# A change to a kernel

A Trainium2 kernel in raw Bass. Each change is traced through the code before it is run; then its result is given, and at the end why.

## The inputs

From the reference program:

~~~python
D_MODEL = 1024
BATCH = 1
SEQ = 512
DEPTH = 2
N_MIXERS = 2
EPS = 1e-6
NEG_INF = -1e30
HG_HEADS = 8
HG_DK = 128
HG_DV = D_MODEL // HG_HEADS
HG_CHUNK = 64
NSA_HEADS = 16
NSA_KV = 4
NSA_GROUP = NSA_HEADS // NSA_KV
NSA_HD = D_MODEL // NSA_HEADS
CMP_LEN = 32
CMP_STRIDE = 16
SEL_LEN = 64
SEL_TOPK = 16
WINDOW = 512
Q_BLOCK = 32
FORCED_SCORE = 1e4
D_FF = 2816
CONV_W = 3
DEPTH_2 = 1
D_MIX = D_MODEL
ATT_WIDTH = D_MIX // 2
POOL_WIDTH = D_MIX - ATT_WIDTH
HEAD_DIM = 64
N_HEADS = ATT_WIDTH // HEAD_DIM
IDX_HEADS = 4
IDX_DIM = 64
IDX_ROPE_DIM = 32
INDEX_TOPK = 256
POOL_WINDOWS = (2, 4, 8, 16)
N_POOL_GROUPS = len(POOL_WINDOWS)
POOL_CH = POOL_WIDTH // N_POOL_GROUPS
ROPE_THETA = 10000.0
NORM_EPS = 1e-6
Q_BLOCK_2 = 128
IN_SPLITS = (ATT_WIDTH, ATT_WIDTH, ATT_WIDTH, IDX_HEADS * IDX_DIM, IDX_DIM, IDX_HEADS, POOL_WIDTH)
IN_COLS = sum(IN_SPLITS)
_drawn_inputs = setup_inputs
def setup_inputs(seed=0):
    out = dict(first_inputs(seed))
    for name, value in second_inputs(seed + 1).items():
        if name != "x":
            out[name + "_2"] = value
    return out
def setup_inputs(seed=0):
    import zlib
    import numpy as np
    out = dict(_drawn_inputs(seed))
    spreads = {}
    factors = {'norm_mix': 4.153,
     'norm_ffn': 4.608,
     'hg_gnorm': 6.855,
     'nsa_cmp_pe': 4.018,
     'ffn_conv_b': 6.146,
     'ffn1_norm_2': 4.722,
     'mix_norm_2': 4.058,
     'q_norm_2': 8.0,
     'k_norm_2': 8.0,
     'ffn2_norm_2': 7.487,
     'pool_scale_2': 2.713}
    for name, (base, spread) in spreads.items():
        noise = np.random.default_rng([zlib.crc32(name.encode()), seed]).standard_normal(out[name].shape)
        drawn = base * np.exp(spread * noise) if base else spread * noise
        out[name] = __import__('jax').numpy.asarray(drawn.astype(out[name].dtype))
    for name, factor in factors.items():
        out[name] = (out[name] * factor).astype(out[name].dtype)
    return out
~~~

## The kernel

This version passes the check below. Parts that the changes do not touch are left out, as marked.

~~~python
import numpy as np
import concourse.bass as bass
import concourse.mybir as mybir
F32 = mybir.dt.float32
F32R = mybir.dt.float32r
I32 = mybir.dt.int32
ALU = mybir.AluOpType
ACT = mybir.ActivationFunctionType
AX = mybir.AxisListType
P = 128
S = 512
D = 1024
KD = D // P
TT = S // P
FF = 2816
KF = FF // P
EPS = 1e-6
NEG = -1e30
RAW = 4
SPL = 2
FIRST = 5
UP_GROUPS = KF // 2
# ... lines 23 to 26 left out
    cols, at = [], {}
    def put(name, a):
        a = np.asarray(a, np.float32).reshape(P, -1)
        at[name] = (sum(c.shape[1] for c in cols), a.shape[1])
# ... lines 31 to 54 left out
class Signal:
    def __init__(self, nc, name, table, found):
        self.sem, self.name, self.n = nc.alloc_semaphore(name), name, 0
        self.table, self.found = table, found
    def up(self, key, by=1):
# ... lines 60 to 62 left out
        return self.sem, by
    def more(self, key, by=16):
        self.n += by
        self.found[self.name, key] = self.n
        return self.sem, by
    def at(self, key):
        if not self.table:
            return self.sem, 1
        return self.sem, self.table[self.name, key]
class Lane:
    def __init__(self, e):
        self.e, self.passed = e, {}
    def wait_ge(self, sem, value):
        if self.passed.get(sem.name, 0) < value:
            self.e.wait_ge(sem, value)
            self.passed[sem.name] = value
SIGNALS = """
unit_multiplied vec_turned x_turned x_squares_summed mod_summed feature_sum
hg_scores hg_turned hg_states_in hg_out head_sum
dsa_scores dsa_turned dsa_out heads_turned
nsa_scores nsa_turned nsa_pair nsa_out pe_turned c_hidden c_value c_scores_by_key c_scores c_turned gates_turned index_heads index_scores pool_mixed out_turned
nsa_exp nsa_kept_act c_gate c_key_high c_kept c_exp c_probs
w_high small_act x_in h_high squared rstd act_evac hg_placed_act hg_turned_kept
head_rstd dsa_exp dsa_kept_act query_high heads_high index_kept relu
w_low mod_unit_added mod_ready small_vec vec_copied x_new scaled h_low dve_evac hg_placed hg_query hg_state head_scaled
nsa_max nsa_rec nsa_kept_vec pe_kept gates_kept c_hidden_bias c_hidden_out c_key_low c_value_kept c_zero_vec c_add c_max c_fac
dsa_max dsa_rec dsa_kept_vec head_summed
heads_low index_acc topk_max topk_out masked rotated_v tables_v pool_corrected pooled out_copied x_by_token x_by_token_kept
hid_conv hid_gated hid_low
squares_added
nsa_bias nsa_scaled key_twice c_zero c_bias c_less c_scaled
w_low_pool dsa_scaled
hg_key hg_total gated_g rotated_q rotated_k pool_step
silu hid_high
mod_rows mod_rows_kept squares_by_vector final_step hid_scaled pool_mean
first_copied up_part pool_sum feature_made
""".split()
class Kernel:
    def __init__(self, nc, io, const_at, table):
        self.nc, self.io, self.const_at = nc, io, const_at
        self.found = {}
        sem = lambda name: Signal(nc, name, table, self.found)
# ... lines 105 to 111 stand in the diff
        self.phase_landed = sem("phase_landed")
        self.pe, self.act, self.dve, self.pool, self.sp = (Lane(e) for e in (nc.tensor, nc.scalar, nc.vector, nc.gpsimd, nc.sync))
        self.vec_at, self.vec_rows = self.vectors()
        self.memory()
        self.plan()
    def __getitem__(self, name):
        return self.sig[name]
    def sb(self, name, shape, dt=F32, at=None):
        size = int(np.prod(shape[1:])) * 4
        if at is None:
            at = self.free
            self.free += (size + LINE - 1) // LINE * LINE
        assert at + size <= self.nc.sbuf_usable_end, (name, at + size)
        return self.nc.alloc_sbuf_tensor_at(name, shape, dt, offset=at)
    def memory(self):
        nc, sb = self.nc, self.sb
        self.free = (nc.sbuf_base + LINE - 1) // LINE * LINE
        self.const = sb("const", [P, self.const_at["ones"][0] + P])
        self.xT = sb("xT", [P, KD, S])
        self.h_at = self.free
        self.h_hi, self.h_lo = sb("h_hi", [P, KD, S], F32R), sb("h_lo", [P, KD, S], F32R)
        self.w_raw = [sb(f"w_raw{i}", [P, 1024]) for i in range(RAW)]
        self.w_hi = [sb(f"w_hi{i}", [P, 1024], F32R) for i in range(SPL)]
        self.w_lo = [sb(f"w_lo{i}", [P, 1024], F32R) for i in range(SPL)]
        self.m_at = self.free
        self.m_raw = [sb(f"m_raw{i}", [P, 1024]) for i in range(2)]
        self.m_acc = sb("m_acc", [P, 5, 1024])
# ... lines 139 to 142 left out
        self.ps = nc.alloc_psum_tensor("ps", [P, 8, S], F32)
        self.eps, self.lb, self.oml = self.small[:, 0:1], self.small[:, 8:16], self.small[:, 16:24]
        self.mod_rows = sb("mod_rows", [P, 1024], at=self.h_at)
        self.first = [self.m_raw[0][:, :], self.m_raw[1][:, :]] + [self.m_acc[:, k, :] for k in (2, 3, 4)]
# ... lines 147 to 152 left out
        at = ar + 81920 + 5 * 512
# ... lines 154 to 156 left out
        self.decay_at = {1: (wide[0], 0), 2: (wide[1], 0), 3: (self.m_acc[:, 4, :], 0), 4: (self.m_acc[:, 4, :], 512),
                         5: (self.m_acc[:, 4, :], 768), 6: (self.m_acc[:, 4, :], 896), 7: (self.m_acc[:, 4, :], 960)}
# ... lines 159 to 170 left out
        at = [self.m_at]
# ... lines 172 to 221 left out
        self.w_raw += [sb(f"w_raw{RAW + j}", [P, 1024], at=ar + 77824 + 4096 * j if j < 4 else m + 20480 + 4096 * (j - 4)) for j in range(MORE_RAW)]
# ... lines 223 to 228 left out
        for tag, base, sq in (("first", ar + 18432, None), ("hg", ar, None), ("ffn_a", ar, ar + 2 * KF * 2048), ("nsa", ar, None)):
# ... lines 230 to 250 left out
    def vectors(self):
        io, at, used = self.io, {}, [0] * 4
# ... lines 253 to 259 left out
        for name in ("norm_mix", "norm_ffn", "final_norm", "ffn1_norm_2", "mix_norm_2", "ffn2_norm_2"):
# ... lines 261 to 268 left out
    def plan(self):
        io, self.unit = self.io, {}
        self.units, self.loads, self.load_at, self.slot, self.slot_before, self.raw_before = [], [], {}, [], [], []
        raw_held, split_held, turn = {}, {}, {"raw": 0, "split": 0}
        self.blocks = {}
        self.mod_b = self.v["ada_b"].rearrange("p (l a k) -> p l a k", l=2, a=6)
        def load(key, pieces, slot=None):
            if slot is None:
                slot, turn["raw"] = turn["raw"], (turn["raw"] + 1) % RAW
# ... lines 278 to 281 left out
        def unit(width, fast=None, slots=SPL):
            u, slot = len(self.units), turn["split"] % slots
            turn["split"] = (slot + 1) % slots
# ... lines 285 to 303 left out
        def ffn(tag, gate_w, up_w, down_w):
            for g in range(PLAIN_GROUPS if tag in FAST else UP_GROUPS):
                pieces = both(gate_w, up_w, 2 * g)
                group((tag, g), lambda u, pieces=pieces: pieces(pairs_of(tag)[u]))
            if tag in FAST:
                for g in range(PLAIN_GROUPS, UP_GROUPS):
# ... lines 310 to 316 left out
            for half in halves_of(tag):
                for pair in range(UP_GROUPS):
                    one([(kk, slice(0, 512), down_w[(2 * pair + kk) * P:(2 * pair + kk + 1) * P, half * 512:half * 512 + 512])
# ... lines 320 to 326 left out
        ffn("ffn_a", io["ffn_w_up"][0][:, 0:FF], io["ffn_w_up"][0][:, FF:2 * FF], io["ffn_w_down"][0])
# ... lines 328 to 339 left out
        for gi, (_, c0, width) in enumerate(DSA_GROUPS):
            group(("dsa", gi), k_tiles(w, slice(c0, c0 + width)), width)
        for gi in HALVES:
            pieces = k_tiles(io["w_out_2"][0], slice(gi * 512, gi * 512 + 512))
            group(("dsa_out", gi), lambda u, pieces=pieces: pieces(OUT_PAIRS["dsa"][u]))
        ffn("ffn_d", io["ffn2_w_gate_2"][0], io["ffn2_w_up_2"][0], io["ffn2_w_down_2"][0])
    def raw_slot(self, u):
        fast = self.units[u][1]
        if fast is None:
            return self.loads[self.load_at[u]][1]
        return fast_slot(fast[1], WEIGHTS_IN.get(fast[2], PRODUCTS[fast[2]][0]))
    def raw(self, u):
        return self.w_raw[self.raw_slot(u)]
    def hi(self, u):
        return self.w_hi[self.slot[u]]
    def lo(self, u):
        return self.w_lo[self.slot[u]]
    def moving(self, feature, kt):
        if feature.startswith("t"):
            return self.feat[feature][:, kt, 0, :], self.feat[feature][:, kt, 1, :]
        kt, tok = kt + 4 * (feature[1] == "2"), slice(256 * (feature[2] == "2"), 256 * (feature[2] == "2") + 256)
        return self.h_hi[:, kt, tok], self.h_lo[:, kt, tok]
    def cb_of(self, tag, j):
        return self.gate_buf[:, j, :] if tag in FAST else self.cb[j][:, :]
    def half(self, t, width):
# ... lines 365 to 379 stand in the diff
HALVES = (1, 0)
PLAIN = {"ffn_b": "ffn_c", "ffn_c": "dsa_in", "dsa": "ffn_d"}
PLAIN_BEFORE = {h_tag: tag for tag, h_tag in PLAIN.items()}
PLAIN_SUMS = {"ffn_b": ("ffn_b", "final"), "ffn_c": ("ffn_c",), "dsa": ("dsa",)}
FAST = ("ffn_a", "ffn_b", "ffn_c", "ffn_d")
PLAIN_GROUPS = 2
MORE_RAW = 6
FAST_SPL = 3
PRODUCTS = {"p5": ("s1", "t1", "Y"), "p1": ("a11", "b11", "X"), "p7": ("s3", "t3", "Z"), "p6": ("s2", "t2", "W"),
            "p2": ("a12", "b21", "X"), "p4": ("a22", "t4", "Z"), "p3": ("s4", "b22", "Y")}
OPENING = ("p5", "p1", "p7", "p6")
WEIGHTS_IN = {"p5": "chain", "p6": "chain", "p3": "chain", "p7": "third"}
OPENS_WITH = {"chain": "a21", "third": "a11"}
LAST_READ = {"chain": "p3", "third": "p7", "a11": "p1", "a12": "p2", "a22": "p4"}
ADDED = {"p6": "a11", "p3": "a12"}
def fast_order():
    return [(g, p) for g in range(PLAIN_GROUPS, UP_GROUPS) for p in PRODUCTS]
def fast_slot(g, name):
    return ("chain", "third", "a11", "a12", "a22").index(name) + (0 if g % 2 else 5)
def sum_signal(g, name):
    return 2 * (g % 2) + (name == "third")
def fast_bank(tag, g, role):
    return up_banks(tag, g)["XYZW".index(role)]
def halves_of(tag):
    return (0, 1) if tag in ("ffn_c", "ffn_d") else HALVES
# ... lines 405 to 407 left out
    first = 4 * ((g + (tag in ("ffn_c", "ffn_d"))) % 2)
    return range(first, first + 4)
OUT_PAIRS = {"hg": (0, 1, 2, 3), "nsa": (0, 1, 2, 3), "dsa": (2, 3, 0, 1)}
# ... lines 411 to 416 left out
def norm_order(tag):
    return list(range(KD)) if tag == "first" else [4 * half + n for half in halves_of(tag) for n in range(4)]
# ... lines 419 to 431 left out
def sync_program(K):
    nc, sp = K.nc, K.sp
    def weights(n):
        key, slot, pieces = K.loads[n]
        raw_free(K, sp, key, K.raw_before[n])
        for kk, cols, src in pieces:
            two = K.w_raw[slot][:, :].rearrange("p (kk c) -> p kk c", kk=4 if type(key) is tuple else 2)
# ... lines 439 to 444 left out
                    nc.sync.dma_start(K.rows[first:first + n, tile, :], src).then_inc(*K.rows_landed.more("all"))
        if u >= FIRST:
            sp.wait_ge(*K["mod_ready"].at(("first", u - FIRST)))
        nc.sync.dma_start(K.first[u % FIRST], K.io["ada_w"][0, u % KD * P:(u % KD + 1) * P, u // KD * D:(u // KD + 1) * D]) \
            .then_inc(*K.first_landed[u % FIRST].up(u, 16))
        if u == 2 * KD - 4:
            weights(0)
    for n in range(1, len(K.loads)):
        weights(n)
    out = K.io["out"].rearrange("b (t p) d -> p (b t) d", p=P)
    for half in halves_of("ffn_d"):
        for t in range(TT):
            cols = slice(half * 512, half * 512 + 512)
            sp.wait_ge(*K["out_copied"].at((t, half)))
            nc.sync.dma_start(out[:, t:t + 1, cols], K.out_tok[:, t:t + 1, cols]).then_inc(*K.out_stored.more("all"))
    sp.wait_ge(*K.out_stored.at("all"))
def tensor_program(K):
    tensor_start(K)
    tensor_hgrn_in(K)
    tensor_hgrn_mix(K)
    tensor_out_proj(K, "hg")
    tensor_norm_rest(K, "hg", 6)
    K.pe.wait_ge(*K["x_new"].at(("hg", 7)))
    K.pe.wait_ge(*K["mod_unit_added"].at((1, 0, KD - 1)))
    tensor_mod_columns(K, (1, 0), 0, 5)
# ... lines 470 to 480 stand in the diff
    tensor_stay_busy(K, 7, 7)
    tensor_ffn(K, "ffn_b")
    tensor_ffn(K, "ffn_c")
    tensor_dsa_in(K)
    tensor_dsa_mix(K)
    tensor_ffn(K, "ffn_d")
def tensor_stay_busy(K, count, bank):
    for _ in range(count):
        K.nc.tensor.matmul(K.ps[:, bank, 0:256], K.ones, K.const[:, :], start=True, stop=True)
def tensor_start(K):
    nc, pe = K.nc, K.pe
    def turn_rows(tile):
        n = K.vec_rows[tile]
        nc.tensor.transpose(K.ps[:, 4 + tile, 0:n], K.rows[0:n, tile, :], K.ident[0:n, 0:n]) \
            .then_inc(*K["vec_turned"].up(tile))
    pe.wait_ge(*K.first_rows_landed.at("all"))
    turn_rows(0)
    pe.wait_ge(*K.x_landed.at("all"))
    for kt in range(KD):
        if kt >= 4:
            pe.wait_ge(*K["x_in"].at(kt - 4))
        for t in range(TT):
            ins = nc.tensor.transpose(K.ps[:, kt % 4, t * P:(t + 1) * P], K.xin[:, t, kt * P:(kt + 1) * P], K.ident)
        ins.then_inc(*K["x_turned"].up(kt))
    pe.wait_ge(*K.rows_landed.at("all"))
# ... lines 506 to 508 left out
    tensor_norm_rest(K, "first", 0)
    pe.wait_ge(*K["vec_copied"].at(3))
    for part in range(2):
        pe.wait_ge(*K["mod_ready"].at(("first", 8 * part + 7)))
        tensor_mod_columns(K, (0, part), part, 4 + part)
        tensor_stay_busy(K, 12 if part == 0 else 5, 7)
def tensor_mod_columns(K, part, slot, bank):
    for n in range(KD):
        ins = K.nc.tensor.matmul(K.ps[:, bank, n:n + 1], K.m_acc[:, slot, n * P:(n + 1) * P], K.ones[:, 0:1], start=True, stop=True)
    ins.then_inc(*K["mod_summed"].up(part))
def tensor_mod_rows(K, layer, bank):
    K.pe.wait_ge(*K["mod_unit_added"].at((0, 5, KD - 1)))
    for half in range(2):
        for slot in range(4):
            ins = K.nc.tensor.matmul(K.ps[32 * slot:32 * slot + 32, bank + half, :], K.ones[:, 0:32],
                                     K.m_acc[:, slot, half * 512:half * 512 + 512], start=True, stop=True)
# ... lines 525 to 530 left out
def tensor_square_sum(K, tag, kt):
    sq, order = K.scratch[tag][0], norm_order(tag)
# ... lines 533 to 540 left out
def tensor_norm_rest(K, tag, first):
    for kt in norm_order(tag)[first:]:
        tensor_square_sum(K, tag, kt)
def tensor_plain_sum(K, tag):
    for n, s in enumerate(PLAIN_SUMS[tag]):
        bank, total = (4 if tag == "ffn_c" else 0) + n, K.plain_sum[s]
        K.pe.wait_ge(*K["squares_by_vector"].at((s, 7)))
        K.pe.wait_ge(*K["x_new"].at((tag, norm_order(tag)[5])))
# ... lines 549 to 553 left out
def tensor_unit_products(K, tag, u, items, done=None, midway=None):
    n = 0
    for at, (out, lhsT, rhs, start, stop) in enumerate(items):
# ... lines 557 to 569 left out
def feature_items(K, u, banks, moving=None, count=KD, by_bank=False, first=0):
# ... lines 571 to 579 left out
def token_items(K, u, banks, width, by_bank=False, features=None, count=KD):
# ... lines 581 to 590 left out
def hid_items(K, u, n, banks, by_token, by_bank=False):
    items, pair = [], n % UP_GROUPS
    hi, lo, hid_hi, hid_lo = K.hi(u), K.lo(u), K.ring_hi[n % 2], K.ring_lo[n % 2]
    order = [(kk, t) for kk in range(2) for t in range(4)]
    for kk, t in sorted(order, key=lambda o: o[1]) if by_bank else order:
        out, opens, ends = K.ps[:, banks[t], :], pair == kk == 0, pair == UP_GROUPS - 1 and kk == 1
# ... lines 597 to 605 left out
def tensor_first_unit(K, h_tag, u0, banks, width=None):
# ... lines 607 to 625 left out
def tensor_group(K, h_tag, u0, banks, width=None, beside=None, tag=None, midway=None, first=False):
# ... lines 627 to 635 left out
        at = (u0 + u, pairs[u])
# ... lines 637 to 663 left out
def tensor_hgrn_mix(K):
# ... lines 665 to 687 left out
    def turn(h):
# ... lines 689 to 745 left out
    for i in range(KD + 5):
        if i < KD:
            scores(6, i)
        for after, fn in ((2, turn), (3, carry), (5, square_sum), (4, output)):
# ... lines 750 to 758 left out
def decay(K, m, h, heads):
    n = S >> m
    tile, at = K.decay_at[m] if m else (K.proj[:, 8:16, :].rearrange("p h t -> p (h t)"), 0)
    return tile[:, at + h * n:at + (h + heads) * n]
def ends(d, a):
    return d.rearrange("p (n a t) -> p n a t", a=2, t=1)[:, :, a, :]
def made_with(h, level):
    return (h | 1 if level <= 5 else h), level
def placed(K, n):
    return K["hg_placed_act"].at(n) if n >= level_number(5, 0) else K["hg_placed"].at(n | 1)
def tensor_out_proj(K, tag):
    pe = K.pe
    pe.wait_ge(*K["mod_ready"].at("mod05"))
    for i, gi in enumerate(HALVES):
        pe.wait_ge(*(K["head_scaled"].at(KD - 1) if i else K["head_rstd"].at((KD - 1, "ln"))))
        for u in range(4):
            tensor_out_unit(K, tag, i, u)
def tensor_out_unit(K, tag, i, u):
    gi, pair = HALVES[i], OUT_PAIRS[tag][u]
    at = K.unit[tag + "_out", gi] + u
    K.pe.wait_ge(*K["h_low"].at((tag + "_out", 2 * pair + 1)))
    K.pe.wait_ge(*w_low(K, at))
    def done(n):
        if i and n and tag not in PLAIN:
            tensor_square_sum(K, tag, norm_order(tag)[n + 2])
# ... lines 784 to 789 stand in the diff
    def beside(u):
        if u == 2:
            tensor_plain_sum(K, before)
    def emptied(g):
        if tag in FAST and g >= PLAIN_GROUPS:
            for role in "WZYX":
                pe.wait_ge(*fast_freed(K, tag, g, role))
        elif before:
            pe.wait_ge(*K["hid_scaled"].at((tag, g, 3)))
        else:
            pe.wait_ge(*K["hid_gated"].at((tag, g, 1)))
            pe.wait_ge(*K["hid_conv"].at((tag, g, 1, 2)))
    for g in range(PLAIN_GROUPS if tag in FAST else UP_GROUPS):
        if g < 2:
            tensor_ffn_banks(K, tag, g)
        else:
            emptied(g - 2)
        tensor_group(K, tag, K.unit[tag, g], up_banks(tag, g), beside=beside if before and g == 0 else None,
                     first=g == 0 and not before)
    if tag in FAST:
        tensor_fast_up(K, tag, emptied)
    for h, half in enumerate(halves_of(tag)):
        banks = range(4 * half, 4 * half + 4)
        emptied(UP_GROUPS - 2 + h)
        if tag in MOD_AMID and h:
            pe.wait_ge(*K["mod_ready"].at("mod1%d" % MOD_AMID[tag][0]))
        for pair in range(UP_GROUPS):
            u, final = K.unit[tag, "down"] + h * UP_GROUPS + pair, pair == UP_GROUPS - 1
            pe.wait_ge(*K["hid_low"].at((tag, h * UP_GROUPS + pair) if tag in FAST else (tag, pair, 1)))
            pe.wait_ge(*K["w_low"].at(u))
            def done(n, h=h):
                if h and n and tag == "ffn_a":
                    tensor_square_sum(K, tag, norm_order(tag)[n + 2])
            if tag == "ffn_d" and h:
                if pair == 0:
                    for t in range(TT):
                        pe.wait_ge(*K["x_by_token_kept"].at(t))
            if tag in FAST:
                items = hid_items(K, u, h * UP_GROUPS + pair, banks, tag == "ffn_d" and h == 1, by_bank=final)
            elif tag == "ffn_d" and h:
                items = token_items(K, (u, pair), banks, 512, by_bank=final, features=(K.hid_hi, K.hid_lo), count=KF)
            else:
                items = feature_items(K, (u, pair), banks, (K.hid_hi, K.hid_lo), KF, by_bank=final)
            tensor_unit_products(K, (tag, half), u, items, done if final else None)
            if tag == "ffn_d" and h == 0 and pair == 4:
                emptied(UP_GROUPS - 1)
                tensor_x_by_token(K, halves_of(tag)[1])
            if tag in MOD_AMID and h == 0 and pair == 8:
                part, slot = MOD_AMID[tag]
# ... lines 839 to 844 stand in the diff
def tensor_ffn_banks(K, tag, g):
    pe = K.pe
    if tag in PLAIN_BEFORE:
        before = PLAIN_BEFORE[tag]
        pe.wait_ge(*K["x_new"].at((before, norm_order(before)[4 * g + 3])))
        if g:
            pe.wait_ge(*K["rstd"].at((before, "ln")))
            if before == "ffn_b":
                pe.wait_ge(*K["final_step"].at("squares"))
        return
    before = {"ffn_a": "hg", "ffn_b": "nsa"}[tag]
    if g == 0:
        pe.wait_ge(*K["rstd"].at((before, "ln")))
    elif tag == "ffn_a":
        pe.wait_ge(*K["mod_ready"].at("mod10"))
    pe.wait_ge(*K["x_new"].at((before, 3)))
FREED_BY = {"X": "gate0", "Y": "gate1", "Z": "up0", "W": "u2"}
def fast_freed(K, tag, g, role):
    if role == "X" and tag not in PLAIN_BEFORE:
        return K["act_evac"].at((tag, "gate", g))
    return K["up_part"].at((tag, g, FREED_BY[role]))
def tensor_fast_up(K, tag, emptied):
    pe, ps = K.pe, K.ps
    for g, product in fast_order():
        u, (_, feature, role) = K.unit[tag, g, product], PRODUCTS[product]
        bank, opens = fast_bank(tag, g, role), product in OPENING
# ... lines 871 to 901 left out
def tensor_nsa_in(K):
# ... lines 903 to 920 left out
    for gi in range(5):
        if gi == 0:
            pe.wait_ge(*K["rstd"].at(("ffn_a", "ln")))
            pe.wait_ge(*K["x_new"].at(("ffn_a", 3)))
# ... lines 925 to 955 left out
def tensor_nsa_mix(K):
# ... lines 957 to 967 left out
    def turn(u, bank):
# ... lines 969 to 1036 left out
    for n in range(UNITS + 3):
# ... lines 1038 to 1061 left out
        if 0 <= n - 2 < UNITS:
            for bank in (4, 5, 6):
                turn(n - 2, bank)
# ... lines 1065 to 1077 left out
def tensor_dsa_in(K):
# ... lines 1079 to 1118 left out
    for gi, (name, _, width) in enumerate(DSA_GROUPS):
        if gi == INDEX:
            pe.wait_ge(*K["x_new"].at(("ffn_c", 3)))
        elif gi == KEYS:
            pe.wait_ge(*K["x_new"].at(("ffn_c", 7)))
# ... lines 1124 to 1136 left out
def tensor_dsa_mix(K):
# ... lines 1138 to 1151 left out
    def turn(u, bank):
# ... lines 1153 to 1183 left out
    for n in range(HEADS + 3):
# ... lines 1185 to 1202 left out
        if 0 <= n - 2 < HEADS:
            for bank in (4, 5, 6):
                turn(n - 2, bank)
# ... lines 1206 to 1216 left out
def tensor_store(K, t, half):
    n = 4 * half + t
    K.pe.wait_ge(*K["x_new"].at(("ffn_d", 4 * half + 3)))
# ... lines 1220 to 1222 left out
def scalar_program(K):
# ... lines 1224 to 1227 left out
    scalar_norm(K, "hg", "ffn_a", lambda kt: K.mod[:, 0, 3, kt:kt + 1], "mod05")
    scalar_ffn(K, "ffn_a", conv=True)
    scalar_rstd(K, "ffn_a")
    scalar_norm_apply(K, "ffn_a", "nsa_in", lambda kt: K.mod[:, 1, 0, kt:kt + 1], "ms11")
# ... lines 1232 to 1246 left out
    if fast is not None and fast[2] in ADDED:
        act.wait_ge(*K["pool_sum"].at((*fast[:2], PRODUCTS[fast[2]][0])))
    elif fast is not None and fast[2] in WEIGHTS_IN:
# ... lines 1250 to 1259 left out
    for tile, first, n, src in K.vec_at.values():
# ... lines 1261 to 1276 left out
def scalar_squares(K, tag, first, last):
    sq, order = K.scratch[tag][0], norm_order(tag)
    for n in range(first, last):
# ... lines 1280 to 1282 left out
        else:
            K.act.wait_ge(*K["x_new"].at((tag, kt)))
# ... lines 1285 to 1289 left out
def scalar_rstd(K, tag):
    act, rstd = K.act, K.scratch[tag][2]
    act.wait_ge(*K["x_squares_summed"].at((tag, norm_order(tag)[-1])))
# ... lines 1293 to 1295 left out
def scalar_norm_apply(K, tag, h_tag, bias, need=None):
# ... lines 1297 to 1302 left out
        K.nc.scalar.activation(hi, t, ACT.Identity, bias=bias(kt)).then_inc(*K["h_high"].up((h_tag, kt)))
# ... lines 1304 to 1307 left out
def scalar_norm(K, tag, h_tag, bias, need=None):
# ... lines 1309 to 1313 left out
def scalar_plain_high(K, tag, n):
    kt = norm_order(tag)[n]
    K.act.wait_ge(*K["x_new"].at((tag, kt)))
# ... lines 1317 to 1319 left out
def scalar_plain_square(K, tag, n):
    kt = norm_order(tag)[n]
    K.act.wait_ge(*K["x_new"].at((tag, kt)))
# ... lines 1323 to 1331 left out
    r, bank = (K.rstd_first if second else K.rstd_of[tag])[:, :], 4 if tag == "ffn_c" else 0
# ... lines 1333 to 1408 left out
        for after, fn in ((2, keep_turned), (5, rstd), (4, square), (6, high)):
# ... lines 1410 to 1443 left out
    K.nc.scalar.add_instruction(mybir.InstLoadActFuncSet(name=K.nc.get_next_instruction_name(), act_func_set_id=LN_EXP, ins=[], outs=[]))
# ... lines 1445 to 1448 left out
def scalar_features(K, tag, u):
    before = PLAIN_BEFORE.get(tag)
    if before and 2 <= u < 4:
        for kt in range(4 * (u - 2), 4 * (u - 2) + 4):
            K.act.wait_ge(*K["x_new"].at((before, kt)))
# ... lines 1454 to 1459 left out
def scalar_fast_up(K, tag, conv):
    nc, act, order, first = K.nc, K.act, fast_order(), K.unit[tag, PLAIN_GROUPS, "p5"]
# ... lines 1462 to 1476 left out
    for n, (g, product) in enumerate(order):
# ... lines 1478 to 1496 left out
        if g == UP_GROUPS - 1 and product in ("p7", "p6"):
            scalar_hid_high(K, tag, int(product == "p6"))
    if conv is not None:
        gate(UP_GROUPS - 1)
def scalar_hid_high(K, tag, n):
    pair, act = n % UP_GROUPS, K.act
    if n < 2:
        act.wait_ge(*K["unit_multiplied"].at(K.unit[tag, UP_GROUPS - 1, ("p5", "p7")[n]]))
    else:
        act.wait_ge(*K["unit_multiplied"].at(K.unit[tag, "down"] + n - 2))
    act.wait_ge(*K["hid_gated"].at((tag, pair, 1) if pair < PLAIN_GROUPS else (tag, pair)))
    K.nc.scalar.activation(K.ring_hi[n % 2][:, :, :], K.hid[:, 2 * pair:2 * pair + 2, :], ACT.Copy).then_inc(*K["hid_high"].up((tag, n)))
def scalar_ffn(K, tag, conv=False):
    nc, act = K.nc, K.act
    for g in range(PLAIN_GROUPS if tag in FAST else UP_GROUPS):
# ... lines 1512 to 1529 left out
    if tag in FAST:
        scalar_fast_up(K, tag, {"ffn_a": 0, "ffn_b": 1}.get(tag))
    down = K.unit[tag, "down"]
    for n in range(KF - 1):
# ... lines 1534 to 1538 left out
        if tag != "ffn_d" and 0 <= n - UP_GROUPS < 4:
            if tag in PLAIN:
                scalar_plain_high(K, tag, n - UP_GROUPS)
                scalar_plain_square(K, tag, n - UP_GROUPS)
            else:
                scalar_squares(K, tag, n - UP_GROUPS, n - UP_GROUPS + 1)
# ... lines 1545 to 1595 left out
        at, w = ROW_AT[t], (t + 1) * P
# ... lines 1597 to 1601 left out
        at, w = {4: (0, 512), 6: (1024, 256)}[bank]
# ... lines 1603 to 1731 left out
        at, w = ROW_AT[t], (t + 1) * P
# ... lines 1733 to 1737 left out
        at, w = {4: (0, 512), 6: (1024, 256)}[bank]
# ... lines 1739 to 1751 left out
        nc.scalar.activation(K.h_hi[:, 4 + n, :], K.ps[:, 4 + n, :], ACT.Copy, scale=K.v["pool_scale"][:, n:n + 1]) \
            .then_inc(*K["h_high"].up(("dsa_out", 4 + n)))
    for n in range(HEADS + 4):
        if 0 <= n - 3 < HEADS:
            keep_turned(n - 3, 4)
            if (n - 3) % 2 == 0:
                keep_turned(n - 3, 6)
        if n == 0:
            for pool in range(4):
                pool_mean(pool)
            for u in range(2):
                for t in (3, 2, 0):
                    weights(u, t)
            for pool in range(4):
                pooled_high(pool)
        if n < HEADS:
            for t in (3, 2, 0, 1) if n >= 2 else (1,):
                weights(n, t)
        if n >= 5 and n % 2:
            high((n - 5) // 2)
def vector_program(K):
    vector_start(K)
    vector_hgrn_in(K)
    vector_hgrn_mix(K)
    vector_out_proj(K, "hg", lambda kt: K.mod[:, 0, 2, kt:kt + 1], 4)
# ... lines 1777 to 1786 stand in the diff
    vector_norm_apply(K, "nsa", "ffn_b", lambda kt: K.mod[:, 1, 4, kt:kt + 1], lambda kt: K.mod[:, 1, 3, kt:kt + 1], "ms14")
    K.nc.vector.tensor_tensor(K.plain_gain["ffn_b"], K.v["final_norm"], K.v["ffn1_norm_2"], ALU.mult).then_inc(*K["small_vec"].up("gain"))
    vector_ffn(K, "ffn_b", lambda kt: K.mod[:, 1, 5, kt:kt + 1], conv=1)
    vector_ffn(K, "ffn_c", lambda kt: 0.5)
    vector_dsa_in(K)
    vector_dsa_mix(K)
    vector_dsa_out(K)
    vector_ffn(K, "ffn_d", lambda kt: 0.5)
def vector_split(K, u):
    if u >= len(K.units):
        return
    dve = K.dve
    dve.wait_ge(*K["w_high"].at(u))
    width = K.units[u][0]
    hi = K.half(K.hi(u), width).bitcast(F32)
    K.nc.vector.tensor_tensor(K.half(K.lo(u), width), K.half(K.raw(u), width), hi, ALU.subtract) \
        .then_inc(*K["w_low"].up(u))
def vector_mod_unit(K, m):
    dve, (layer, part, slot), kt = K.dve, MOD_BESIDE[m // KD], m % KD
    raw, acc, c = mod_buffer(K, m), K.m_acc[:, slot, :], K.cvec[:, kt:kt + 1]
    dve.wait_ge(*K.mod_landed[mod_signal(m)].at(m))
    if kt == 0:
        ins = K.nc.vector.tensor_scalar(acc, raw, c, None, ALU.mult)
    else:
        dve.wait_ge(*K["mod_unit_added"].at((layer, part, kt - 1)))
        ins = K.nc.vector.scalar_tensor_tensor(acc, raw, c, acc, ALU.mult, ALU.add)
    ins.then_inc(*K["mod_unit_added"].up((layer, part, kt)))
def vector_mod_add(K, layer, part, bank):
    K.dve.wait_ge(*K["mod_summed"].at((layer, part)))
    K.nc.vector.tensor_tensor(K.mod[:, layer, part, :], K.ps[:, bank, 0:KD], K.mod_b[:, layer, part, :], ALU.add) \
        .then_inc(*K["mod_ready"].up(f"mod{layer}{part}"))
# ... lines 1818 to 1823 left out
def vector_scales(K, layer, part, gain):
    dst = K.mod[:, layer, part, :]
    K.dve.wait_ge(*K["mod_ready"].at(f"mod{layer}{part}"))
    K.nc.vector.scalar_tensor_tensor(dst, dst, 1.0, K.v[gain][:, layer * KD:(layer + 1) * KD], ALU.add, ALU.mult) \
        .then_inc(*K["mod_ready"].up(f"ms{layer}{part}"))
def vector_start(K):
# ... lines 1830 to 1845 left out
    for u in range(2 * KD):
        part, kt, slot = u // KD, u % KD, u % FIRST
        acc, c = K.m_acc[:, part, :], K.cvec[:, kt:kt + 1]
# ... lines 1849 to 1858 left out
        elif u == KD + 4:
            vector_mod_add(K, 0, 0, 4)
    vector_split(K, 0)
    vector_mod_add(K, 0, 1, 5)
    vector_scales(K, 0, 1, "norm_mix")
# ... lines 1864 to 1871 left out
def vector_norm_apply(K, tag, h_tag, scale, bias, need=None):
# ... lines 1873 to 1889 left out
def vector_plain_low(K, tag, n):
    kt = norm_order(tag)[n]
# ... lines 1892 to 1900 left out
def vector_plain_tail(K, tag, gain, unit):
    order = norm_order(tag)
# ... lines 1903 to 1920 left out
def vector_final_x(K, kt):
# ... lines 1922 to 1927 left out
    K.nc.vector.scalar_tensor_tensor(K.xT[:, kt, :], K.xT[:, kt, :], K.v["final_norm"][:, kt:kt + 1], K.rstd_first[:, :],
                                     ALU.mult, ALU.mult).then_inc(*K["x_new"].up(("final", kt)))
# ... lines 1930 to 1958 left out
def vector_hgrn_mix(K):
# ... lines 1960 to 1963 left out
        n, (_, _, _, scT, ps) = level_number(-1, 2 * p + 1), hgrn_pair(K, p)
# ... lines 1965 to 1968 left out
        n, hs, (_, _, _, scT, ps) = level_number(m, 2 * p + 1), 1 << m, hgrn_pair(K, p)
# ... lines 1970 to 2032 left out
    vector_scales(K, 0, 4, "norm_ffn")
# ... lines 2034 to 2038 left out
        for after, fn in ((3, states), (5, normed), (6, low)):
            if 0 <= i - after < KD:
                fn(i - after)
def vector_add_to_x(K, tag, kt, gain):
    x = K.xT[:, kt, :]
    if tag.startswith("ffn"):
        last = K.unit[tag, "down"] + (halves_of(tag).index(kt // 4) + 1) * UP_GROUPS - 1
# ... lines 2046 to 2048 left out
    K.nc.vector.scalar_tensor_tensor(x, K.ps[:, kt, :], gain(kt), x, ALU.mult, ALU.add).then_inc(*K["x_new"].up((tag, kt)))
def vector_out_proj(K, tag, gain, beside=None):
# ... lines 2051 to 2103 left out
def vector_fast_up(K, tag, conv):
    nc, dve, first, before = K.nc, K.dve, K.unit[tag, PLAIN_GROUPS, "p5"], PLAIN_BEFORE.get(tag)
    gate_buf, gate_raw, u2 = K.gate_buf, K.gate_raw, K.u2[:, :, :]
    early, late = slice(0, 256), slice(256, 512)
    part = lambda g, name: K["up_part"].at((tag, g, name))
# ... lines 2109 to 2121 left out
    def gated(g):
        dve.wait_ge(*K["silu"].at((tag, g)))
        dve.wait_ge(*(part(g, "up0") if before is None else part(g, "scaled")))
        nc.vector.tensor_tensor(two(g), two(g), gate_buf[:, :, :], ALU.mult).then_inc(*K["hid_gated"].up((tag, g)))
    order = fast_order()
    for n, (g, product) in enumerate(order):
# ... lines 2128 to 2138 left out
        if product == "p6":
            dve.wait_ge(*K["first_copied"].at((tag, g)))
            nc.vector.tensor_tensor(u2, bank(g, "W"), u2, ALU.subtract).then_inc(*made(g, "u2"))
            dve.wait_ge(*part(g, "u2"))
            nc.vector.tensor_tensor(two(g)[:, :, late], u2, bank(g, "Z"), ALU.add).then_inc(*made(g, "u3"))
            dve.wait_ge(*part(g, "u3"))
# ... lines 2145 to 2150 left out
        elif product == "p3":
            late_gate = gate_buf if conv is None else gate_raw
            nc.vector.tensor_tensor(late_gate[:, :, late], bank(g, "Y"), u2, ALU.subtract).then_inc(*made(g, "gate1"))
            if conv is None:
                dve.wait_ge(*part(g, "gate1"))
# ... lines 2156 to 2161 left out
        if g == UP_GROUPS - 1 and product in ("p6", "p2"):
            vector_hid_low(K, tag, int(product == "p2"))
    if conv is not None:
        end_conv(UP_GROUPS - 1)
    gated(UP_GROUPS - 1)
def vector_hid_low(K, tag, n):
    pair, ring = n % UP_GROUPS, n % 2
    K.dve.wait_ge(*K["hid_high"].at((tag, n)))
    K.nc.vector.tensor_tensor(K.ring_lo[ring][:, :, :], K.hid[:, 2 * pair:2 * pair + 2, :], K.ring_hi[ring][:, :, :].bitcast(F32), ALU.subtract) \
        .then_inc(*K["hid_low"].up((tag, n)))
def vector_ffn(K, tag, gain, conv=None):
    nc, dve, cb = K.nc, K.dve, [K.cb_of(tag, j) for j in range(2)]
    before = PLAIN_BEFORE.get(tag)
    if conv is not None:
        wt, bias = K.v[f"conv_w{conv}"].rearrange("p (w k) -> p w k", w=3), K.v[f"conv_b{conv}"]
    for g in range(PLAIN_GROUPS if tag in FAST else UP_GROUPS):
# ... lines 2178 to 2214 left out
                nc.vector.tensor_tensor(ups[j], K.ps[:, banks[2 + j], :], factors, ALU.mult).then_inc(*K["hid_scaled"].up((tag, g, 2 + j)))
        if tag in FAST and g == PLAIN_GROUPS - 1:
            vector_split(K, u0 + 7)
        for j in range(2):
            dve.wait_ge(*K["silu"].at((tag, g, j)))
            if conv is None:
                dve.wait_ge(*K["hid_scaled"].at((tag, g, 2 + j)))
            nc.vector.tensor_tensor(K.hid[:, 2 * g + j, :] if tag in FAST else cb[j], cb[j], ups[j], ALU.mult).then_inc(*K["hid_gated"].up((tag, g, j)))
        for j in range(0 if tag in FAST else 2):
            hi = K.hid_hi[:, 2 * g + j, :]
            dve.wait_ge(*K["hid_high"].at((tag, g, j)))
            nc.vector.tensor_tensor(K.hid_lo[:, 2 * g + j, :], cb[j], hi.bitcast(F32), ALU.subtract) \
                .then_inc(*K["hid_low"].up((tag, g, j)))
    if tag in FAST:
        vector_fast_up(K, tag, conv)
    down, order = K.unit[tag, "down"], norm_order(tag)
    if tag == "ffn_c":
        dve.wait_ge(*K["x_new"].at(("final", KD - 1)))
    for n in range(KF - 1):
        vector_split(K, down + n + 2)
        if tag in FAST and n + 2 < KF:
            vector_hid_low(K, tag, n + 2)
        for m in mods_beside(tag, n):
            vector_mod_unit(K, m)
        if tag in MOD_AMID and n == 9:
# ... lines 2240 to 2245 stand in the diff
        if tag in PLAIN and 0 <= n - UP_GROUPS < 4:
            vector_plain_low(K, tag, n - UP_GROUPS)
        if tag == "ffn_d" and 2 <= n - UP_GROUPS < 6:
            vector_store(K, n - UP_GROUPS - 2, order[0] // 4)
    if tag in PLAIN:
        vector_plain_tail(K, tag, gain, down + KF + 1)
    elif tag == "ffn_d":
        for t in range(TT):
            vector_add_by_token(K, t, halves_of(tag)[1], gain(0))
    else:
        for kt in order[4:]:
            vector_add_to_x(K, tag, kt, gain)
def vector_nsa_in(K):
    nc, dve = K.nc, K.dve
    def clear():
        dve.wait_ge(*K["mod_summed"].at((1, 4)))
        nc.vector.memset(K.c_hs[:, :, :], 0.0)
        nc.vector.memset(K.vbd[:, :, :, :], 0.0).then_inc(*K["c_zero_vec"].up(0))
    def keep_positions():
        pe = K.ps[0:64, 4, 0:64].rearrange("p (a l) -> p a l", a=2)
        dve.wait_ge(*K["pe_turned"].at(0))
        dve.wait_ge(*K["c_zero"].at(0))
        nc.vector.tensor_copy(K.nc_kv[0:64, :, 4, 0:32], pe)
        nc.vector.tensor_copy(K.nc_kv[64:P, :, 4, 0:31], pe[:, :, 1:32]).then_inc(*K["pe_kept"].up(0))
    def evac(gi, n):
# ... lines 2271 to 2318 left out
        at, w, head = ROW_AT[t], (t + 1) * P, unit_of(u)[1]
# ... lines 2320 to 2399 left out
def vector_dsa_in(K):
    nc, dve = K.nc, K.dve
    rounds = iter([(t, n) for t in (3, 2, 1) for n in range(P // 8)])
    def part(t):
        return K.mask[:, K.mask_off[t]:K.mask_off[t] + (t + 1) * P]
    def top_k_rounds(number):
        for _ in range(number):
            t, n = next(rounds)
            m, mx8 = part(t), K.small[:, 192:200]
# ... lines 2409 to 2434 left out
    def index_scores(t):
        w, m = (t + 1) * P, part(t)
# ... lines 2437 to 2482 left out
    at, w = ROW_AT[t], (t + 1) * P
# ... lines 2484 to 2497 left out
        at, w = {5: (512, 512), 6: (1024, 256)}[bank]
# ... lines 2499 to 2525 left out
        if n in (4, 6):
            vector_split(K, K.unit["dsa_out", 1] + n // 2 - 2)
        if n >= 5 and n % 2:
            low((n - 5) // 2)
def vector_add_by_token(K, t, half, gain):
    x = K.out_tok[:, t, half * 512:(half + 1) * 512]
    K.dve.wait_ge(*(K["unit_multiplied"].at(K.unit["ffn_d", "down"] + KF - 1) if t == TT - 1 else K["feature_sum"].at((("ffn_d", half), t))))
    K.nc.vector.scalar_tensor_tensor(x, K.ps[:, 4 + t, :], gain, x, ALU.mult, ALU.add).then_inc(*K["out_copied"].up((t, half)))
def vector_store(K, t, half):
    K.dve.wait_ge(*K["out_turned"].at((t, half)))
    K.nc.vector.tensor_copy(K.out_tok[:, t, half * 512:(half + 1) * 512], K.ps[:, 4 * half + t, :]) \
        .then_inc(*K["out_copied"].up((t, half)))
def gpsimd_program(K):
    K.pool.wait_ge(*K["mod_ready"].at("mod01"))
    for m in range(5):
        o, w = K.const_at[f"level{m}"]
        K.nc.gpsimd.dma_start(K.c2[f"level{m}"], K.io["const2"][:, o:o + w]).then_inc(*K.levels_landed.more("hg"))
    for m in range(34):
        gpsimd_mod_load(K, m)
        if 13 <= m < 20:
            gpsimd_decay(K, m - 12)
    gpsimd_hgrn_mix(K)
    for m in range(34, 39):
        gpsimd_mod_load(K, m)
    gpsimd_squares(K, "hg")
# ... lines 2551 to 2563 stand in the diff
    gpsimd_squares(K, "nsa")
    gpsimd_features_raw(K, "ffn_b")
    gpsimd_sums(K, "ffn_b")
    for m in range(MODS_A, 80):
        gpsimd_mod_load(K, m)
    gpsimd_plain_squares(K, "ffn_b")
    if "ffn_c" in FAST:
        gpsimd_sums(K, "ffn_c")
    gpsimd_plain_squares(K, "ffn_c")
    gpsimd_phase(K, "dsa", "ffn_c")
    gpsimd_dsa(K)
    gpsimd_plain_squares(K, "dsa")
    gpsimd_sums(K, "ffn_d")
def gpsimd_features_raw(K, tag):
    K.pool.wait_ge(*K["h_low"].at((tag, KD - 1)))
    for j in range(4):
        two = slice(2 * j, 2 * j + 2)
        K.pool.wait_ge(*K["w_low"].at(K.unit[tag, 0] + min(j + 3, 5)))
        K.nc.gpsimd.tensor_tensor(K.features_raw[:, two, :], K.h_hi[:, two, :].bitcast(F32), K.h_lo[:, two, :].bitcast(F32), ALU.add) \
            .then_inc(*K["pool_sum"].up((tag, "raw", j)))
def gpsimd_sums(K, tag):
    def add(g, name, block, after, value):
        slot = fast_slot(g, after)
        K.pool.wait_ge(*value)
        out = K.w_raw[slot][:, :].rearrange("p (kk c) -> p kk c", kk=4)
        K.nc.gpsimd.dma_start(out, K.blocks[tag, g, block], accum_op=ALU.add).then_inc(*K.sum_landed[sum_signal(g, after)].up((tag, g, name), 16))
# ... lines 2590 to 2595 left out
    def summed(g, product, after):
        chain, block = K.w_raw[fast_slot(g, "chain")][:, :], ADDED[product]
        K.pool.wait_ge(*K.raw_landed[fast_slot(g, block)].at((tag, g, block)))
        K.pool.wait_ge(*K["w_low"].at(K.unit[tag, g, after]))
        K.nc.gpsimd.tensor_tensor(chain, chain, K.w_raw[fast_slot(g, block)][:, :], ALU.add).then_inc(*K["pool_sum"].up((tag, g, PRODUCTS[product][0])))
    first(PLAIN_GROUPS)
    third(PLAIN_GROUPS)
    for g in range(PLAIN_GROUPS, UP_GROUPS):
        summed(g, "p6", "p5")
        if g + 1 < UP_GROUPS:
            first(g + 1)
        summed(g, "p3", "p6")
        if g + 1 < UP_GROUPS:
            third(g + 1)
def gpsimd_square(K, tag, n):
    sq, acc, order = K.scratch[tag][0], K.sq_sum[tag], norm_order(tag)
    K.pool.wait_ge(*K["squared"].at((tag, order[n])))
    if n > 1:
        K.pool.wait_ge(*K["squares_added"].at((tag, n - 1)))
    K.nc.gpsimd.tensor_tensor(acc[:, :], sq[0][:, :] if n == 1 else acc[:, :], sq[n % 2][:, :], ALU.add) \
        .then_inc(*K["squares_added"].up((tag, n)))
def gpsimd_squares(K, tag):
    for n in range(1, 4):
        gpsimd_square(K, tag, n)
def gpsimd_plain_squares(K, tag):
    for n in range(1, 4):
        for s in PLAIN_SUMS[tag]:
            sq, total = K.plain_sq[s], K.plain_sum[s][:, :]
            K.pool.wait_ge(*K["squared"].at((s, n)))
            if n > 1:
                K.pool.wait_ge(*K["squares_added"].at((s, n - 1)))
            K.nc.gpsimd.tensor_tensor(total, sq[0][:, :] if n == 1 else total, sq[n % 2][:, :], ALU.add) \
                .then_inc(*K["squares_added"].up((s, n)))
# ... lines 2629 to 2635 stand in the diff
    elif started:
        tag = "ffn_a" if m < MODS_A else "ffn_b"
        K.pool.wait_ge(*K["unit_multiplied"].at(K.unit[tag, "down"] - 1))
        K.pool.wait_ge(*K["hid_gated"].at((tag, UP_GROUPS - 1)))
    K.nc.gpsimd.dma_start(mod_buffer(K, m), K.io["ada_w"][layer, kt * P:(kt + 1) * P, part * D:(part + 1) * D]) \
        .then_inc(*K.mod_landed[mod_signal(m)].up(m, 16))
def gpsimd_decay(K, m):
    K.pool.wait_ge(*(K["hg_total"].at(m - 1) if m > 1 else K["small_vec"].at(("f", KD - 1))))
    d = decay(K, m - 1, 0, KD)
    K.nc.gpsimd.tensor_tensor(decay(K, m, 0, KD).unsqueeze(2), ends(d, 0), ends(d, 1), ALU.mult).then_inc(*K["hg_total"].up(m))
def gpsimd_hgrn_mix(K):
    nc, pool = K.nc, K.pool
    def key_pair(m, p):
        k, hs = hgrn_pair(K, p)[2], 1 << m
        if m:
            pool.wait_ge(*K["hg_scores"].at(level_number(m, 2 * p + 1)))
            pool.wait_ge(*K["hg_key"].at((2 * p + 1, m)))
            pool.wait_ge(*K["hg_total"].at(m))
        else:
            pool.wait_ge(*K["hg_scores"].at(level_number(-1, 2 * p + 1)))
            pool.wait_ge(*K["small_vec"].at(("f", 2 * p + 1)))
        first = halves(k, hs)[:, :, 0, :]
        nc.gpsimd.tensor_tensor(first, first, ends(decay(K, m, 2 * p, 2), 1).broadcast_to([P, S // hs, hs]), ALU.mult) \
            .then_inc(*K["hg_key"].up((2 * p + 1, m + 1)))
    def key(m, h):
# ... lines 2661 to 2663 left out
        first = halves(k, hs)[:, :, 0, :]
# ... lines 2665 to 2682 left out
def gpsimd_phase(K, tag, after):
    nc = K.nc
    K.pool.wait_ge(*(K["hid_gated"].at((after, UP_GROUPS - 1)) if after in FAST and after in PLAIN else K["hid_low"].at((after, UP_GROUPS - 1, 1)) if after in PLAIN else
                     K["x_squares_summed"].at((after, norm_order(after)[-1]))))
# ... lines 2687 to 2699 left out
def gpsimd_nsa(K):
# ... lines 2701 to 2714 left out
    def both_halves(n):
        pool.wait_ge(*K["dve_evac"].at(("nsa", 3, n)))
        for half in range(2):
            own, other, at = own_rows(half), own_rows(half + 1), 2 * n + half
            for part, t in enumerate((K.nk, K.nk_lo)):
                pool.wait_ge(*(K["key_twice"].at((n, half, 0)) if part else K["key_twice"].at((n, 0, 1)) if half else
                               K["key_twice"].at((n - 1, 1, 1)) if n else K["c_bias"].at((0, 3))))
                nc.gpsimd.tensor_copy(t[other, at, :], t[own, at, :].bitcast(F32)).then_inc(*K["key_twice"].up((n, half, part)))
# ... lines 2723 to 2826 left out
    K = Kernel(nc, io, const_at, table)
# ... lines 2828 to 2852 left out
~~~

## The check

Each version is built for the chip and then run in the instruction-level simulator with its race detector on. The run must end, and the outputs must be finite and agree with the reference within bounds. A version can fail by a data race, a semaphore race, a deadlock, NaN or inf, wrong values, a read of memory that it has not written, or a refusal by the build. The simulator fills memory that was never written with NaN and refuses most reads of bytes that still belong to an earlier tile.

## Change 1, to the kernel above

~~~diff
--- before.py
+++ after.py
@@ -105,7 +105,7 @@
         self.sig = {n: sem(n) for n in SIGNALS}
         self.raw_landed = [sem(f"raw_landed{i}") for i in range(RAW + MORE_RAW)]
         self.sum_landed = [sem(f"sum_landed{i}") for i in range(4)]
-        self.mod_landed = [sem(f"mod_landed{i}") for i in range(3)]
+        self.mod_landed = [sem(f"mod_landed{i}") for i in range(4)]
         self.first_landed = [sem(f"first_landed{i}") for i in range(FIRST)]
         self.first_rows_landed, self.rows_landed, self.x_landed = sem("first_rows_landed"), sem("rows_landed"), sem("x_landed")
         self.levels_landed, self.out_stored = sem("levels_landed"), sem("out_stored")
@@ -365,15 +365,15 @@
         return t[:, :].rearrange("p (a b) -> p a b", a=2)[:, :, 0:width]
 MODS_HG, MODS_A = 40, 72
 def mod_signal(m):
-    return m % 3 if MODS_HG <= m < MODS_A else m % 2
+    return m % 4 if MODS_HG <= m < MODS_A else m % 2
 def mod_buffer(K, m):
     if m >= MODS_A:
         return K.m_acc[:, 2 + m % 2, :]
-    return (K.m_raw[0][:, :], K.m_raw[1][:, :], K.m_acc[:, 4, :])[mod_signal(m)]
+    return (K.m_raw[0][:, :], K.m_raw[1][:, :], K.m_acc[:, 4, :], K.w_raw[RAW][:, :])[mod_signal(m)]
 def mods_beside(tag, n):
     if tag == "ffn_a":
-        first = MODS_HG + n + (n + 1) // 2
-        return range(first, min(first + 1 + (n + 1) % 2, MODS_A))
+        turn = n - 1 - (n > UP_GROUPS)
+        return range(MODS_HG + 2 * turn, MODS_HG + 2 * turn + 2) if n != UP_GROUPS and 0 <= turn < (MODS_A - MODS_HG) // 2 else ()
     return range(MODS_A + n, MODS_A + n + 1) if tag == "ffn_b" and n < KD else ()
 MOD_BESIDE = [(0, 2, 0), (0, 3, 1), (0, 4, 2), (0, 5, 3), (1, 0, 0), (1, 1, 0), (1, 2, 1), (1, 3, 2), (1, 4, 3), (1, 5, 4)]
 POOL_SQUARES = ("hg", "ffn_a", "nsa")
@@ -470,11 +470,7 @@
     tensor_stay_busy(K, 4, 7)
     tensor_ffn(K, "ffn_a")
     tensor_norm_rest(K, "ffn_a", 6)
-    K.pe.wait_ge(*K["x_new"].at(("ffn_a", 7)))
-    for part in (2, 3, 4):
-        K.pe.wait_ge(*K["mod_unit_added"].at((1, part, KD - 1)))
-        tensor_mod_columns(K, (1, part), part - 1, part + 3)
-    tensor_stay_busy(K, 1, 3)
+    tensor_stay_busy(K, 4, 3)
     tensor_nsa_in(K)
     tensor_nsa_mix(K)
     tensor_norm_rest(K, "nsa", 6)
@@ -784,6 +780,7 @@
     items = feature_items(K, (at, pair), range(4 * gi, 4 * gi + 4), by_bank=u == 3, first=2 * OUT_PAIRS[tag][0])
     tensor_unit_products(K, (tag, gi), at, items, done if u == 3 else None)
 MOD_AMID = {"ffn_a": (1, 0), "ffn_b": (5, 4)}
+MODS_IN_SECOND_HALF = {2: 2, 4: 3, 8: 4}
 def tensor_ffn(K, tag):
     pe = K.pe
     before = PLAIN_BEFORE.get(tag)
@@ -839,6 +836,11 @@
                 emptied(UP_GROUPS - 1)
                 pe.wait_ge(*K["mod_unit_added"].at((1, part, KD - 1)))
                 tensor_mod_columns(K, (1, part), slot, 0)
+            if tag == "ffn_a" and h and pair in MODS_IN_SECOND_HALF:
+                part = MODS_IN_SECOND_HALF[pair]
+                pe.wait_ge(*K["x_new"].at((tag, norm_order(tag)[3])))
+                pe.wait_ge(*K["mod_unit_added"].at((1, part, KD - 1)))
+                tensor_mod_columns(K, (1, part), part - 1, part + 3)
             if h and 1 <= pair < 5:
                 if tag == "ffn_d":
                     tensor_store(K, pair - 1, halves_of(tag)[0])
@@ -1777,10 +1779,9 @@
     vector_norm_apply(K, "hg", "ffn_a", lambda kt: K.mod[:, 0, 4, kt:kt + 1], lambda kt: K.mod[:, 0, 3, kt:kt + 1], "ms04")
     vector_mod_add(K, 1, 0, 5)
     vector_ffn(K, "ffn_a", lambda kt: K.mod[:, 0, 5, kt:kt + 1], conv=0)
+    vector_mod_add(K, 1, 4, 7)
+    vector_scales(K, 1, 4, "norm_ffn")
     vector_norm_apply(K, "ffn_a", "nsa_in", lambda kt: K.mod[:, 1, 1, kt:kt + 1], lambda kt: K.mod[:, 1, 0, kt:kt + 1], "ms11")
-    for part in (2, 3, 4):
-        vector_mod_add(K, 1, part, part + 3)
-    vector_scales(K, 1, 4, "norm_ffn")
     vector_nsa_in(K)
     vector_nsa_mix(K)
     vector_out_proj(K, "nsa", lambda kt: K.mod[:, 1, 2, kt:kt + 1])
@@ -2240,6 +2241,8 @@
             vector_mod_add(K, 1, MOD_AMID[tag][0], 0)
             if tag == "ffn_a":
                 vector_scales(K, 1, 1, "norm_mix")
+        if tag == "ffn_a" and n - UP_GROUPS - 2 in MODS_IN_SECOND_HALF:
+            vector_mod_add(K, 1, MODS_IN_SECOND_HALF[n - UP_GROUPS - 2], MODS_IN_SECOND_HALF[n - UP_GROUPS - 2] + 3)
         if n == UP_GROUPS:
             for kt in order[:4]:
                 vector_add_to_x(K, tag, kt, gain)
@@ -2551,13 +2554,13 @@
     gpsimd_mod_load(K, 39)
     gpsimd_features_raw(K, "ffn_a")
     gpsimd_sums(K, "ffn_a")
-    for m in range(MODS_HG, MODS_HG + 20):
+    for m in range(MODS_HG, MODS_HG + 24):
         gpsimd_mod_load(K, m)
     for n in range(1, 4):
         gpsimd_square(K, "ffn_a", n)
-        for m in range(MODS_HG + 18 + 2 * n, MODS_HG + 20 + 2 * n):
+        for m in range(MODS_HG + 22 + 2 * n, MODS_HG + 24 + 2 * n):
             gpsimd_mod_load(K, m)
-    for m in range(MODS_HG + 26, MODS_A):
+    for m in range(MODS_HG + 30, MODS_A):
         gpsimd_mod_load(K, m)
     gpsimd_phase(K, "nsa", "ffn_a")
     gpsimd_nsa(K)
@@ -2629,7 +2632,7 @@
 def gpsimd_mod_load(K, m):
     layer, part, slot = MOD_BESIDE[m // KD]
     kt = m % KD
-    started, ahead = (0, 2) if m < MODS_HG else (MODS_HG, 3) if m < MODS_A else (MODS_A, 2)
+    started, ahead = (0, 2) if m < MODS_HG else (MODS_HG, 4) if m < MODS_A else (MODS_A, 2)
     if m - ahead >= started:
         before = MOD_BESIDE[(m - ahead) // KD]
         K.pool.wait_ge(*K["mod_unit_added"].at((before[0], before[1], (m - ahead) % KD)))
~~~

### Trace

1. Diff, in order.
- `mod_landed` grows from 3 to 4 semaphores.
- `mod_signal` becomes `m % 4` for 40 <= m < 72, and `mod_buffer` gains `K.w_raw[RAW]`, which is w_raw[4].
- `mods_beside("ffn_a", n)` gets a new schedule.
- In the tensor program, the column sums of parts 2, 3, 4 leave the tail of ffn_a, the waits on `x_new` (ffn_a,7) and `mod_unit_added` go with them, and the busy matmuls into bank 3 go from 1 to 4.
- `MODS_IN_SECOND_HALF` puts those sums into banks 5, 6, 7 after pairs 2, 4, 8 of the second down half.
- In the vector program, `vector_mod_add` for parts 2 and 3 moves into the down loop. Part 4 and its scales come right after `vector_ffn`.
- In gpsimd, the load ranges are shifted by 4, and `ahead` becomes 4.

2. Does the new schedule cover m = 40..71 exactly once and in order? UP_GROUPS is 11 and the loop is `for n in range(KF - 1)`, so n = 0..20. At n=0 turn is -1, giving (). n=1 gives 40,41; n=4 gives 46,47; n=10 gives turn 9, 58,59; n=11 gives (). n=12 gives turn 10, 60,61; n=14 gives 64,65; n=17 gives turn 15, 70,71. n=18 gives turn 16, which `turn < 16` rejects. All 32 units appear once, so the `kt - 1` chain stays whole.

3. Does gpsimd load the same set in order? `range(40, 64)` comes first. Then n=1 gives `range(64, 66)`, n=2 gives 66,67, n=3 gives 68,69, and last `range(70, 72)`. This is complete.

4. Can two loads share a landing semaphore or buffer in flight? m=40,41,42,43 take semaphores 0..3 and buffers m_raw[0], m_raw[1], m_acc[4], w_raw[4]. m=44 waits for `mod_unit_added` of m=40, which itself waited on `mod_landed[0]` for 40. Semaphore 0 last served m=38. Its unit (1,0,6) was consumed before the (1,0) column sum, which `vector_mod_add(K, 1, 0, 5)` awaits before the ffn. m=72 and 73 return to semaphores 0 and 1 after 68 and 69 were consumed. One DMA per semaphore is open at a time, as the Trainium skill's DMA page asks for 16-step waits.

5. Who else holds w_raw[4]? `fast_slot` gives index plus 0 for odd g and plus 5 for even g, so slot 4 is a22 of odd g, last at g=9. The first four loads take the `elif started` branch, since m - 4 < 40 for 40..43. They wait on `unit_multiplied` of down - 1, the last fast up product (g=10, p3). That product follows p4 of g=9 on TensorE, which needed the high and low splits of the raw block. So both raw readers and the DMA that filled the slot are finished. Down units take their slot from `turn["raw"] ... % RAW`, so 0..3 only. The accumulating DMAs go only to chain and third slots, and g=9's are long consumed. Slot 4 is next filled for ffn_b, behind the nsa loads in SP's order.

6. Could an arena tensor share ar+77824..81919 during the down half? The squares scratch of ffn_a is given at ar + 2*22*2048 = ar+90112, above it. `hid`, ring and `sq_sum` are placed in left-out lines, so their addresses cannot be checked. Most of `hid` is written during the fast up phase while slot 4 holds weights, so it is likely disjoint. The ring's first writes wait for p5 and p7 of g=10, the readers of the t1 and t3 features; that points to feature space. `sq_sum` stays an unseen address.

7. After the down half, nsa buffers may cover the slot. m=71 (71 % 4 = 3) is its last occupant, read by VectorE at n=17. `gpsimd_phase` waits for `x_squares_summed` of the last tile. TensorE issues that after its pair 8 wait on `mod_unit_added` (1,4,7), so the read is complete before it.

8. PSUM banks: `halves_of("ffn_a")` is (1, 0), so h=0 uses banks 4..7 and h=1 uses 0..3. `norm_order` is 4,5,6,7,0,1,2,3, and element 3 is tile 7. The new sums wait on `x_new` (ffn_a,7), which VectorE raises after reading banks 4, 5, 6 and 7 in order. Banks 5, 6, 7 are then free while 0..3 accumulate.

Might square sums sit in 5..7? Their bank is left out. The earlier version wrote 5..7 after `tensor_norm_rest` with no wait on `rstd`, so a sum bank there would have raced with ScalarE's read. Banks 0..3 are occupied, which leaves bank 4. By the PSUM page, a first matmul clears has_written only in its own bank, so open sums in 0..4 survive.

9. Do the VectorE adds meet the sums? The condition is n - 13 in {2, 4, 8}: n=15 adds part 2 from bank 5, n=17 part 3 from bank 6, and n=21 is outside the loop. Part 4 would be lost there, but `vector_mod_add(K, 1, 4, 7)` after `vector_ffn` reads bank 7. Each part is added once, and `ms14` follows `mod14`.

10. Deadlock, part 2: TensorE sums after down unit 13. That unit needs `w_low` and `hid_low` from VectorE n=11, m=55 from n=8 and `x_new` from n=11. VectorE waits at n=15. Part 3 is summed after unit 15, needing n=13 results (m=63 at n=13), against a wait at n=17. Part 4 is summed after unit 19, needing m=71 and the unit 19 splits from n=17, and VectorE waits only after n=20. No cycle appears.

11. Deadlock through gpsimd: m=63 waits for m=59, done at n=10, before any square. Square 1 needs ScalarE's square of n=12, whose `hid_high` wait reaches unit 12, prepared at VectorE n=10. Loads 64,65 then serve VectorE n=14. Square 2 needs unit 13, and 66,67 serve n=15. Square 3 needs unit 14, prepared at n=12, and 68,69 serve n=16; 70,71 need only m=66,67 and serve n=17. Every edge points backwards.

12. The tail: do four matmuls into bank 3 race with VectorE reading tile 3? The removed wait named tile 7, which never covered bank 3. `tensor_norm_rest(K, "ffn_a", 6)` handles tiles 2 and 3, and ScalarE makes tile 3's square after `x_new` (ffn_a,3). The sum line is left out, but it consumes that square, and the read of bank 3 precedes it.

13. Accumulator slots: slot 0 restarts at n=1, after (1,0) was summed. Slot 1 starts at n=5. Slot 2 starts at n=9, slightly earlier than before. Slot 3 starts at n=14; if w_raw[8] overlays it, its last block was g=10's a12, closed by down - 1. `clear()` waits on `mod_summed` (1,4), now earlier, with all readers of slots 1..3 done. VectorE's nsa norm now follows the adds, so the orders toward nsa banks only tighten.

14. Operands: w_raw[4] is fp32 [P, 1024], the same shape as m_raw. One more semaphore on a total near 155 stays under the 256 on the core, of which some are reserved.

15. Weighing: no fault follows from the printed lines. The riskiest new access is the DMA into w_raw[4], closed by `K["unit_multiplied"].at(K.unit[tag, "down"] - 1)`. The residual risk is an unseen alias of that slot. The forecast is a pass.

Verdict before the run: it passes the check (chance of passing: 86 in 100).

### Result

The version passed the check. It also gave the right result on a Trainium2 chip.

## Why change 1 passed

A near version failed with a data race:

~~~text
PsumBankConflict: PSUM bank conflict (core 0): PE WRITE(ps) and the earlier DVE READ(ps) both use PSUM bank 7, partitions 0-31, and nothing orders them: the earlier instruction is DVE instruction #560 and engine PE is only synchronized with DVE instructions through #559.
Prior Instruction I-19986 : DVE TensorTensor wait:S[mod_summed]>=8 out=[dt.float32@mod_64_set+80:[[96, 128], [1, 8]]] in=[dt.float32@ps_set+3584:[[4096, 128], [1, 8]], dt.float32@vecs_66_set+80:[[512, 128], [1, 8]]] op=AluOpType.add  update:S[mod_ready]++1
[cut]
~~~

From that version to this one:

~~~diff
--- before.py
+++ after.py
@@ -471,5 +471,5 @@
     tensor_ffn(K, "ffn_a")
     tensor_norm_rest(K, "ffn_a", 6)
-    tensor_stay_busy(K, 4, 7)
+    tensor_stay_busy(K, 4, 3)
     tensor_nsa_in(K)
     tensor_nsa_mix(K)
~~~

The place most easily broken is the end of ffn_a. Part 4 is summed into bank 7, and VectorE reads that bank with `vector_mod_add(K, 1, 4, 7)` only after `vector_ffn` ends. TensorE no longer waits there. It goes through `tensor_norm_rest(K, "ffn_a", 6)` straight to filler matmuls.

With `tensor_stay_busy(K, 4, 3)` the filler writes bank 3. VectorE's last read of that bank raised `x_new` for tile 3. ScalarE's square waits for it, and TensorE's last square sum consumes that square (that line is left out), so the read is likely ordered by this chain.

The near version had `tensor_stay_busy(K, 4, 7)`. Its message names DVE #560, a TensorTensor add reading `ps_set+3584`. As 7 × 512 = 3584, that is bank 7. The output `mod_64_set+80` is layer 1, part 4 (48 + 32), so this is that very add. PE was synchronized only through #559, likely the tile 3 update of x, one instruction too early.

The rule comes from the message and from the PSUM page of the Trainium skill: two engines' accesses to one bank and quadrant must be ordered.

The trace in hindsight. The forecast was right. Step 12 decided it: it asked whether the filler into bank 3 meets VectorE's read of tile 3 and closed it through `x_new`, the square and the last sum. Step 9 placed the part 4 add after `vector_ffn`, but no step said that bank 7 would be unsafe for the filler.

Steps 6, 8 and 12 rested on left-out lines: the address of `sq_sum`, the square-sum bank (inferred to be 4), and the sum that consumes the square. Step 13 left the w_raw[8] overlay conditional, and step 5 rested the refill of slot 4 on SP's order alone, since the wait in `raw_free` is left out. The pass settles the alias, bank and cycle doubts for the simulator, and the chip run gave the right result.

To carry over. When a PSUM read is moved past the last semaphore another engine waits on, check every later write of that bank by that engine, filler matmuls included, for a wait that covers this exact read and not the instruction before it.
